# A change to a kernel

A Trainium2 kernel in raw Bass. Each change is traced through the code before it is run; then its result is given, and at the end why.

## The inputs

From the reference program:

~~~python
D_MODEL = 1024
BATCH = 1
SEQ = 256
DEPTH = 2
N_MIXERS = 2
N_ATTN_LAYERS = (DEPTH + 1) // 2
N_HGRN_LAYERS = DEPTH // 2
ATT_HEADS = 16
ATT_HEAD_DIM = 64
ATT_KV_HEADS = 2
Q_LORA_RANK = 256
IDX_HEADS = 8
IDX_DIM = 128
INDEX_TOPK = 256
Q_BLOCK = 128
ATT_KV_DIM = ATT_KV_HEADS * ATT_HEAD_DIM
ATT_IN_DIM = Q_LORA_RANK + 2 * ATT_KV_DIM + IDX_DIM + IDX_HEADS
HGRN_EXPAND = 128
HGRN_HEADS = D_MODEL // HGRN_EXPAND
HGRN_F_DIM = HGRN_HEADS * HGRN_EXPAND
HGRN_V_DIM = D_MODEL // HGRN_HEADS
HGRN_CHUNK = 64
HGRN_IN_DIM = 2 * HGRN_F_DIM + D_MODEL + D_MODEL
D_FF = -(-8 * D_MODEL // (3 * 256)) * 256
ROPE_THETA = 500000.0
ATT_ROT_DIM = ATT_HEAD_DIM // 4
IDX_ROT_DIM = IDX_DIM // 4
DEEPNORM_ALPHA = (2 * DEPTH) ** 0.25
DEEPNORM_BETA = (8 * DEPTH) ** -0.25
LN_EPS = 1e-5
RMS_EPS = 1e-6
DEPTH_2 = 1
CHUNK = 64
GLA_HEADS = 4
GLA_DK = 128
GLA_DV = 256
GLA_LOWRANK = 16
GLA_GATE_TEMP = 16.0
MLA_HEADS = 8
MLA_Q_LORA = 384
MLA_KV_LORA = 256
MLA_NOPE = 128
def setup_inputs(seed=0):
    out = dict(first_inputs(seed))
    for name, value in second_inputs(seed + 1).items():
        if name != "x":
            out[name + "_2"] = value
    return out
def setup_inputs(seed=0):
    import zlib
    import numpy as np
    out = dict(_drawn_inputs(seed))
    spreads = {}
    factors = {'att_g_cq': 7.5,
     'att_g_ik': 7.673,
     'att_b_ik': 8.0,
     'hgrn_g_norm': 7.647,
     'gla_norm_2': 27.536,
     'q_norm_2': 8.0,
     'kv_norm_2': 8.0,
     'b_gate_2': 8.0,
     'post_mix_norm_2': 3.307,
     'pre_ffn_norm_2': 3.423,
     'post_ffn_norm_2': 17.106,
     'b_a2_2': 3.976}
    for name, (base, spread) in spreads.items():
        noise = np.random.default_rng([zlib.crc32(name.encode()), seed]).standard_normal(out[name].shape)
        drawn = base * np.exp(spread * noise) if base else spread * noise
        out[name] = __import__('jax').numpy.asarray(drawn.astype(out[name].dtype))
    for name, factor in factors.items():
        out[name] = (out[name] * factor).astype(out[name].dtype)
    return out
~~~

## The kernel

This version passes the check below. Parts that the changes do not touch are left out, as marked.

~~~python
import math
import numpy as np
import concourse.bass as bass
from concourse import mybir
from contextlib import ExitStack
F32 = mybir.dt.float32
F32R = mybir.dt.float32r
BF16 = mybir.dt.bfloat16
I32 = mybir.dt.int32
ALU = mybir.AluOpType
ACT = mybir.ActivationFunctionType
AX = mybir.AxisListType
T = 256
D = 1024
P = 128
KD = D // P
DFF = -(-8 * D // (3 * 256)) * 256
NF = DFF // P
# ... lines 19 to 25 left out
MH, MN, MR, MV = 8, 128, 64, 128
QL2, KVL2 = 384, 256
CH = 64
NCH = T // CH
LEVELS = [128, 64, 32, 16, 8, 4, 2, 1]
MASKED = [0] + LEVELS[2:]
BIG = 1e30
NOT_CAUSAL, TAKEN = -3.0e38, -3.3e38
MAGIC = 1.5 * 2.0 ** 23
HX = [("f", 0), ("q", 0), ("g", 0), ("q", 1), ("f", 1), ("q", 2), ("g", 1), ("f", 2), ("q", 3), ("g", 2), ("f", 3), ("g", 3)]
# ... lines 36 to 41 stand in the diff
class Signal:
    def __init__(self, sem):
        self.sem, self.n, self.read = sem, 0, {}
    def up(self, k=1):
        self.n += k
        return k
    def now(self):
        return self.n
    def due(self, engine, k=1):
        self.read[id(engine)] = self.read.get(id(engine), 0) + k
        return self.read[id(engine)]
    def seen(self, engine):
        return self.read.get(id(engine), 0)
    def skip(self, engine, k):
        self.read[id(engine)] = self.read.get(id(engine), 0) + k
def weight_tiles(A):
    tiles, marks = [], {}
    def mark(name):
        marks[name] = len(tiles)
    def rows(w, a, b):
        return w[a * P:b * P].reshape(b - a, P, -1).transpose(1, 0, 2).reshape(P, -1)
    def columns(w, a, n):
        tiles.append(w.reshape(KD, P, -1)[:, :, a:a + n].transpose(1, 0, 2).reshape(P, -1))
    def column_blocks(name, w, a, count):
        mark(name)
        for j in range(count):
            columns(w, a + 256 * j, 256)
    def row_blocks(name, w):
        mark(name)
        for j in range(w.shape[0] // (2 * P)):
            tiles.append(rows(w, 2 * j, 2 * j + 2))
# ... lines 73 to 81 stand in the diff
    columns(w_att, 0, 256)
    tiles.append(np.concatenate([keys, np.zeros((P, TW - KD * IW), keys.dtype)], axis=1))
    tiles.append(rows(A["att_w_iq"][0], 0, 2))
    columns(w_att, 256, 256)
    tiles.append(rows(A["att_w_uq"][0], 0, 2))
    row_blocks("wo", A["att_w_o"][0])
    ffn("ffn0", A["ffn_w_gate"][0], A["ffn_w_up"][0], A["ffn_w_down"][0])
    w_h = A["hgrn_w_in"][0]
    row_blocks("hi", w_h[:, 2 * D:3 * D])
    mark("hx")
    for kind, j in HX:
# ... lines 93 to 106 left out
    column_blocks("gate", A["w_gate_2"][0], 0, 8)
    mark("uq")
    KQ, HR = QL2 // P, MR // 2
    uq = A["w_uq_2"][0].reshape(KQ, P, MH, MN + MR)
    def padded(x):
        return np.concatenate([x, np.zeros((P, TW - x.shape[1]), x.dtype)], axis=1)
    tiles.append(padded(np.concatenate(
        [uq[k, :, :, MN + x * HR:MN + (x + 1) * HR].reshape(P, -1) for k in range(KQ) for x in range(2)], axis=1)))
    for j in range(2):
        tiles.append(padded(np.concatenate([uq[k, :, 4 * j:4 * j + 4, 0:MN].reshape(P, -1) for k in range(KQ)], axis=1)))
    mark("ukv")
    for j in range(2):
        tiles.append(A["w_ukv_2"][0].reshape(2, P, -1)[:, :, j * 1024:(j + 1) * 1024].transpose(1, 0, 2).reshape(P, -1))
# ... lines 120 to 124 left out
    return np.stack(tiles), marks
def constants(A):
    inv24, inv_t = A.pop("inv24"), A.pop("inv_t")
    vectors = np.concatenate([np.asarray(A.pop(n)).reshape(-1, P) for n in (
        "b_gate_2", "hgrn_lb_logits", "b_a2_2", "gla_norm_2", "q_norm_2", "kv_norm_2", "hgrn_g_norm", "att_g_cq")])
    spread = [np.broadcast_to(np.asarray(A.pop(n)).reshape(1, -1), (P, P)) for n in ("att_g_ik", "att_b_ik")]
    return np.concatenate([vectors.T, *spread, np.broadcast_to(inv24, (P, 24)), inv_t], axis=1)
# ... lines 132 to 134 left out
def build(nc, A, out, marks):
    ctx = ExitStack()
    at = [SCRATCH + 128]
    with ctx:
# ... lines 139 to 148 left out
        wh = sb("wh", [P, RING, ROW], F32R)
        until_line(0)
        with nc.sbuf_tensor("stage", [P, RING, ROW], F32) as stage:
            pass
        wl = sb("wl", [P, RING, ROW], F32R)
        def tile_of(ring_of, n, a=0, b=TW):
            return ring_of[:, n % RING, SHIFT[n] + a:SHIFT[n] + b]
        x_res = sb("x_res", [P, 2, D])
        until_line(0)
        xh = sb("xh", [P, KD, T], F32R)
        xl = sb("xl", [P, KD, T], F32R)
        ident = sb("ident", [P, P])
# ... lines 161 to 178 left out
        with ExitStack() as placed:
# ... lines 180 to 182 left out
            oh, ol, mixed_l, lat_h = inside("oh", KD), inside("ol", KD), inside("mixed_l", KD), inside("lat_h", 5)
            placed.enter_context(nc.sbuf_tensor("below_lat_l", [P, 18080 - 13568], F32))
            lat_l = inside("lat_l", 5)
        hh = sb("hh", [P, NF, T], F32R)
        hl = sb("hl", [P, NF, T], F32R)
# ... lines 188 to 199 left out
        above = 2 * NF * T
        r = cut(above, KD, T)
        silu_g, hp = cut(above, 2, 2, 256), cut(above + 1024, 2, 2, 256)
# ... lines 203 to 205 left out
        qt, iqt = cut(4096, KD, T), cut(6144, KD, T)
# ... lines 207 to 211 left out
        x_raw = cut(0, KD, T)
# ... lines 213 to 234 left out
        gates, sg, gv = cut(0, 16, T), cut(4096, KD, T), cut(6144, 2, D)
# ... lines 236 to 243 left out
        qn, kn, vm, rr = cut(6144, KD, T), cut(8192, KD, T), cut(10240, 2, D), cut(13728, 4, T)
# ... lines 245 to 248 left out
        ps = ctx.enter_context(nc.psum_tensor("ps", [P, 8, 512], F32))
# ... lines 250 to 253 left out
        hi_done, lo_done, used = sem("hi_done"), sem("lo_done"), sem("used")
# ... lines 255 to 262 left out
        gu_ps, tp_ps, hh_done, v0_ps = signals("gu_ps tp_ps hh_done v0_ps")
# ... lines 264 to 276 left out
        s_done, h_mul, h_ready = signals("s_done h_mul h_ready")
# ... lines 278 to 281 left out
        b2_d, b2_a, ha_ps, ha_done, z_ps, z_done, nz_done, sp_done, gb_done, kdec_e, gqh_done, gates_done = signals(
            "b2_d b2_a ha_ps ha_done z_ps z_done nz_done sp_done gb_done kdec_e gqh_done gates_done")
        ga_ps, ga_at, go_ps, go_sq, go_mean, go_rs, ya_done, g_normed = signals(
            "ga_ps ga_at go_ps go_sq go_mean go_rs ya_done g_normed")
        lat_scaled, kx_done, lat_ps, lat_hi, lat_lo, krot_done, kp_done, kn_ps, m_a, m_d = signals(
            "lat_scaled kx_done lat_ps lat_hi lat_lo krot_done kp_done kn_ps m_a m_d")
        ml_ps, ml_read, mx_done, mp_done, mt_ps, mt_done, mo_ps, mo_done, mf_ps, oh_up, ol_up = signals(
            "ml_ps ml_read mx_done mp_done mt_ps mt_done mo_ps mo_done mf_ps oh_up ol_up")
        FIRST = dict(marks)
# ... lines 291 to 297 stand in the diff
        KQ = QL2 // P
        HR = MR // 2
        come = [16 * (n // RING + 1) for n in tiles]
        def load(sp, n):
            if n >= RING:
                sp.wait_ge(used, n - RING + 1)
            if n == 1:
                sp.dma_start(tile_of(stage, 1, 0, KD * IW), A["tiles"][1, :, 0:KD * IW]).then_inc(stage_in[1], 16)
                return
            sp.dma_start(tile_of(stage, n), A["tiles"][n]).then_inc(stage_in[ring(n)], 16)
        def ring(n):
            return n % RING
        def hi(act, n):
            act.wait_ge(stage_in[ring(n)], come[n])
            part = (0, KD * IW if n == 1 else TW)
            nc.scalar.activation(tile_of(wh, n, *part), tile_of(stage, n, *part), ACT.Copy).then_inc(hi_done, 1)
        def lo(pool, n):
            pool.wait_ge(hi_done, n + 1)
            nc.gpsimd.tensor_tensor(tile_of(wl, n), tile_of(stage, n), tile_of(wh, n).bitcast(F32), ALU.subtract
            ).then_inc(lo_done, 1)
        his = [1]
        def hi_until(act, n):
            while his[0] <= min(n, len(tiles) - 1):
                hi(act, his[0])
                his[0] += 1
        V = nc.vector
        mm = nc.tensor.matmul
        def mm3(out_, lhs, rhs, start, stop, skip=False):
            (lh, ll), (rh, rl) = lhs, rhs
            mm(out_, lh, rh, start=start, stop=False, skip_group_check=skip)
            mm(out_, lh, rl, start=False, stop=False, skip_group_check=skip)
            return mm(out_, ll, rh, start=False, stop=stop, skip_group_check=skip)
        def low_ready(pe, n):
            if n == 1:
                pe.wait_ge(first_lo.sem, 5)
            else:
                pe.wait_ge(lo_done, n - 1)
        def tile_a(pe, n, b, kt=KD, width=256, m_cols=(0, 128), x0=0, done=True, fresh=None, src=None, only=None):
            low_ready(pe, n)
            high, low = src or (xh, xl)
            for m, c in enumerate(m_cols):
                if only not in (None, m):
                    continue
                for k in range(kt):
# ... lines 342 to 344 left out
                    last = mm3(ps[:, b + m // 2, m % 2 * T:(m % 2 + 1) * T],
                               (tile_of(wh, n, o, o + P), tile_of(wl, n, o, o + P)), (high[:, x0 + k, :], low[:, x0 + k, :]),
                               k == 0, k == kt - 1)
            if done:
                last.then_inc(used, 1)
            return last
        def tile_b(pe, n, outs, kt=KD, width=256, cols=256, done=True, fresh=None):
            low_ready(pe, n)
            for t, c, out_ in outs:
                x = slice(t * P, (t + 1) * P)
                for k in range(kt):
# ... lines 356 to 358 left out
                    last = mm3(out_, (xh[:, k, x], xl[:, k, x]),
                               (tile_of(wh, n, o, o + cols), tile_of(wl, n, o, o + cols)), k == 0, k == kt - 1)
            if done:
                last.then_inc(used, 1)
            return last
        def rows_t(pe, n, t, bank, k_hi, k_lo, start, stop, src=None, halves=(0, 1)):
            low_ready(pe, n)
            x = slice(t * P, (t + 1) * P)
            high, low = src or (xh, xl)
            for c in halves:
                for k in range(2):
                    o = k * D + c * 512
                    last = mm3(ps[:, bank + c, :], (high[:, k_hi + k, x], low[:, k_lo + k, x]),
                               (tile_of(wh, n, o, o + 512), tile_of(wl, n, o, o + 512)), start and k == 0, stop and k == 1, skip=True)
            return last
        def setup_pool(pool):
            nc.gpsimd.memset(ident[:], 0.0).then_inc(pool_step.sem, pool_step.up())
            pool.wait_ge(pool_step.sem, pool_step.now())
            nc.gpsimd.affine_select(out=ident[:], in_=ident[:], compare_op=ALU.not_equal, fill=1.0, base=0,
# ... lines 378 to 390 left out
            nc.gpsimd.affine_select(out=causal, in_=causal, compare_op=ALU.is_ge, fill=NOT_CAUSAL, base=0,
                                    pattern=[[-1, P]], channel_multiplier=1)
            nc.gpsimd.memset(eps[:, 1:2], RMS_EPS).then_inc(consts.sem, consts.up())
        def setup_pool2(pool):
            nc.gpsimd.iota(row_i, [[0, CH]], base=0, channel_multiplier=1)
            nc.gpsimd.iota(col_i, [[1, CH]], base=0, channel_multiplier=0).then_inc(numbers.sem, numbers.up())
# ... lines 397 to 408 left out
        for bits in (8, 8, 8):
            unit = 2.0 ** (math.floor(math.log2(left)) - bits + 1)
            TURN.append(math.floor(left / unit) * unit)
            left -= TURN[-1]
        TURN.append(left)
        def step(dve, ins):
            ins.then_inc(dve_step.sem, dve_step.up())
            dve.wait_ge(dve_step.sem, dve_step.now())
        def reduce_angles(dve, x, n, y, width):
# ... lines 418 to 421 left out
            step(dve, V.tensor_scalar(n, n, MAGIC, MAGIC, ALU.add, ALU.subtract))
# ... lines 423 to 451 left out
        def setup_dve2(dve):
# ... lines 453 to 455 left out
            V.tensor_tensor(lb_x[:, 8:16], l1, top, ALU.subtract).then_inc(lb_in.sem, lb_in.up())
# ... lines 457 to 498 left out
            V.tensor_tensor(lb, lb, lb_x[:, 0:8], ALU.subtract).then_inc(dve_step.sem, dve_step.up())
# ... lines 500 to 503 left out
        def bank2(b):
            return ps[:, b, :].rearrange("p (k t) -> p k t", k=2)
        def bank4(b):
            return ps[:, b, :].rearrange("p (k n) -> p k n", k=4)
        def setup_x_act(act):
# ... lines 509 to 511 left out
            for c in range(4):
                nc.scalar.activation(two(xh, c), two(x_raw, c), ACT.Copy).then_inc(xh_done.sem, xh_done.up())
            act.wait_ge(stage_in[0], 16)
            for c in range(4):
                part = (c * QUARTER, (c + 1) * QUARTER)
                ins = nc.scalar.activation(tile_of(wh, 0, *part), tile_of(stage, 0, *part), ACT.Copy)
                if c < 3:
                    ins.then_inc(first_hi.sem, first_hi.up())
                else:
                    ins.then_inc(hi_done, 1)
# ... lines 522 to 560 left out
        def dsa_pe(pe):
# ... lines 562 to 571 left out
            last.then_inc(used, 1)
# ... lines 573 to 579 left out
            last.then_inc(used, 1)
# ... lines 581 to 617 left out
            query(2, 0, (4, 5)).then_inc(used, 1)
# ... lines 619 to 643 left out
            keys_part(1, range(KD)).then_inc(used, 1)
            pe.wait_ge(scored.sem, 2)
            query(4, 0, (1, 3)).then_inc(q_ps.sem, q_ps.up())
            query(4, 1, (6, 7)).then_inc(used, 1)
# ... lines 648 to 687 left out
            for j in range(4):
                rows_t(pe, t_wo + j, 1, 6, 2 * j, 2 * j, j == 0, j == 3).then_inc(used, 1)
                if j == 2:
                    flip_pe(pe, 0, 4, x_res)
        def attend_pe(pe, pairs, logits, weighted, warm=0):
# ... lines 693 to 702 left out
            for i in range(pairs):
# ... lines 704 to 707 left out
                if i >= 1:
                    pe.wait_ge(pts_done.sem, pts_done.seen(pe) + 1)
# ... lines 710 to 718 left out
        def attend_act(act, pairs, scale, outputs):
            def exps(i):
                act.wait_ge(nmx_ready.sem, nmx_ready.due(act))
                for e in range(2):
                    for t, (c0, c1) in enumerate(((0, P), (P, 3 * P))):
                        at = 8 + 8 * (i % 2) + 2 * e + t
                        x = lg[i % 3][:, e, c0:c1]
                        ins = nc.scalar.activation(x, x, ACT.Exp, bias=small[:, at + 4:at + 5], scale=scale,
                                                   accum_out=small[:, 16 + at:17 + at])
                ins.then_inc(p_ready.sem, p_ready.up())
# ... lines 729 to 741 left out
        def attend_dve(dve, pairs, scale, bias, outputs):
            def masked(i):
                dve.wait_ge(lg_ps.sem, lg_ps.due(dve))
                x = lg[i % 3]
                if i >= 3:
                    dve.wait_ge(pt_ps.sem, pt_ps.seen(dve) + i - 2)
# ... lines 748 to 759 left out
            def normalised(i):
# ... lines 761 to 764 left out
                for e in range(2):
                    for t, (c0, c1) in enumerate(((0, P), (P, 3 * P))):
                        x = lg[i % 3][:, e, c0:c1]
                        w = at + 4 + 2 * e + t
                        ins = V.tensor_scalar(x, x, small[:, w:w + 1], None, ALU.mult)
                ins.then_inc(pn_ready.sem, pn_ready.up())
# ... lines 771 to 784 left out
        def dsa_act(act):
            act.wait_ge(consts.sem, consts.due(act, 2))
            act.wait_ge(used, 1)
# ... lines 788 to 824 left out
            for c, b in enumerate((1, 3, 6, 7)):
                act.wait_ge(ix_ps.sem, ix_ps.due(act))
                nc.scalar.activation(two(relus[1], c), bank2(b), ACT.Relu).then_inc(relu_done.sem, relu_done.up())
# ... lines 828 to 836 left out
            act.wait_ge(used, 4)
            nc.scalar.activation(kr, bank2(2), ACT.Copy).then_inc(kr_done.sem, kr_done.up())
# ... lines 839 to 858 left out
            for c in range(4):
                act.wait_ge(qt_ps.sem, qt_ps.due(act))
                nc.scalar.activation(two(qt, c), bank2(Q_BANK[c]), ACT.Copy).then_inc(qt_done.sem, qt_done.up())
# ... lines 862 to 866 left out
        def dsa_dve(dve):
# ... lines 868 to 873 left out
            dve.wait_ge(used, 2)
# ... lines 875 to 909 left out
            dve.wait_ge(used, 3)
# ... lines 911 to 951 left out
            dve.wait_ge(used, 5)
# ... lines 953 to 958 left out
            def outputs(i):
                V.tensor_tensor(xl[:, i, :], ps[:, 6 + i % 2, 0:T], xh[:, i, :].bitcast(F32), ALU.subtract
                ).then_inc(x_ready.sem, x_ready.up())
            attend_dve(dve, HEADS // 2, HD ** -0.5, sbias[:], outputs)
        def dsa_pool(pool):
# ... lines 964 to 974 left out
            gp.tensor_tensor(lo_, m[0], m[1], ALU.subtract)
# ... lines 976 to 985 left out
        def load_gain(act, slot, row):
            nc.scalar.dma_start(gain[slot], row.partition_broadcast(P)).then_inc(gains_in, 16)
        def flip_pe(pe, t, bank, src):
            for b in range(2):
                pe.wait_ge(xn_ready.sem, xn_ready.due(pe))
                for k in range(4):
                    c = (4 * b + k) * P
                    last = nc.tensor.transpose(ps[:, bank + b, k * P:(k + 1) * P], src[:, t, c:c + P], ident[:])
                last.then_inc(xt_ps.sem, xt_ps.up())
        def flip_act(act, t, bank):
            for b in range(2):
                act.wait_ge(xt_ps.sem, xt_ps.due(act))
                nc.scalar.activation(xh[:, 4 * b:4 * b + 4, t * P:(t + 1) * P], bank4(bank + b), ACT.Copy
                ).then_inc(xh_done.sem, xh_done.up())
        def flip_dve(dve, t, bank):
            for b in range(2):
                dve.wait_ge(xh_done.sem, xh_done.due(dve))
                to, of = (w[:, 4 * b:4 * b + 4, t * P:(t + 1) * P] for w in (xl, xh))
                V.tensor_tensor(to, bank4(bank + b), of.bitcast(F32), ALU.subtract
# ... lines 1005 to 1024 left out
        def layer_norm_dve(dve, t, bank, g, b_, gains, done):
# ... lines 1026 to 1033 left out
            V.scalar_tensor_tensor(out=y, in0=y, scalar=mean_of(t), in1=wide(gain[g]), op0=ALU.subtract, op1=ALU.mult
# ... lines 1035 to 1056 left out
        def pre_act(act, t, bank):
# ... lines 1058 to 1067 left out
            for b in range(2):
                nc.scalar.activation(ps[:, bank + b, :], x_res[:, t, b * 512:(b + 1) * 512], ACT.Copy,
                                     scale=stat[:, 36 + t:37 + t]).then_inc(h2_ready.sem, h2_ready.up())
        def pre_dve(dve, t, bank, g):
            for b in range(2):
                c = slice(b * 512, (b + 1) * 512)
                dve.wait_ge(h2_ready.sem, h2_ready.due(dve))
                V.tensor_tensor(hs[:, t, c], ps[:, bank + b, :], gain[g][:, c], ALU.mult
                ).then_inc(xn_ready.sem, xn_ready.up())
        def arrived(dve, t, base):
            if t == 0:
                dve.wait_ge(y0_ps.sem, y0_ps.due(dve))
            else:
# ... lines 1081 to 1087 stand in the diff
                p, h = (n - base) // 2, (n - base) % 2
                low_ready(pe, n)
                x = slice(t * P, (t + 1) * P)
                for k in part:
                    o = k * 512
                    last = mm3(ps[:, pair_bank(G, p, t), :], (xh[:, 4 * h + k, x], xl[:, 4 * h + k, x]),
                               (tile_of(wh, n, o, o + 512), tile_of(wl, n, o, o + 512)), h + k == 0, h == 1 and k == 3, skip=True)
# ... lines 1095 to 1107 stand in the diff
                if i == after:
                    product(base + i, 0, range(0, 2))
                    flip(pe)
                    last = product(base + i, 0, range(2, 4))
                else:
                    last = product(base + i, 0)
                if i % 2:
                    last.then_inc(gu_ps.sem, gu_ps.up())
                if i == 2 and after is None:
                    flip(pe)
            for i in range(4):
                if i < 2:
                    pe.wait_ge(x_ready.sem, x_ready.due(pe))
# ... lines 1121 to 1147 stand in the diff
            for j in range(PAIRS - 4, PAIRS):
                if src is hs and j == PAIRS - 1:
                    down(j, 1, (0,))
                    flip_pe(pe, 0, G + 2, src)
                    down(j, 1, (1,)).then_inc(used, 1)
                elif src is None and j == PAIRS - 1:
                    down(j, 1, (0,)).then_inc(y1_ps.sem, y1_ps.up())
                    down(j, 1, (1,)).then_inc(used, 1)
                else:
                    down(j, 1).then_inc(used, 1)
                if src is x_res and j == PAIRS - 2:
                    flip_pe(pe, 0, G + 2, src)
            h_mul.skip(pe, 2 * PAIRS)
            h_ready.skip(pe, PAIRS)
# ... lines 1162 to 1205 stand in the diff
        def level_bank(h):
            return 0 if h >= 6 else 4
        def at_c():
            return ps[:, 3, 0:2 * CH].rearrange("p (i t) -> p i t", i=2)
        def hgrn_pe(pe):
            for j in range(4):
                if j < 2:
                    pe.wait_ge(x_ready.sem, x_ready.due(pe))
                last = rows_t(pe, t_hi + j, 0, 4, 2 * j, 2 * j, j == 0, j == 3)
# ... lines 1215 to 1217 left out
            for j in range(4):
                if j < 2:
                    pe.wait_ge(x_ready.sem, x_ready.due(pe))
                rows_t(pe, t_hi + j, 1, 6, 2 * j, 2 * j, j == 0, j == 3).then_inc(used, 1)
            def f_tile(j):
                if j:
                    pe.wait_ge(grown.sem, 7 * (j - 1) + 1)
                tile_a(pe, t_hx + HX.index(("f", j)), 0)
            def x_tile(n):
# ... lines 1227 to 1230 left out
                if kind == "q":
                    tile_a(pe, t_hx + HX.index((kind, j)), b)
                else:
                    tile_b(pe, t_hx + HX.index((kind, j)), [(t, 0, ps[:, b, t * T:(t + 1) * T]) for t in range(2)])
# ... lines 1235 to 1276 left out
            def turn(j):
                pe.wait_ge(normed.sem, j + 1)
                for e in range(2):
                    for t in range(2):
                        last = nc.tensor.transpose(ps[:, TURNED[j], e * T + t * P:e * T + (t + 1) * P],
                                                   hgate[:, j, t, e * P:(e + 1) * P], ident[:])
                last.then_inc(xt_ps.sem, xt_ps.up())
# ... lines 1284 to 1306 left out
            turn(0)
# ... lines 1308 to 1313 left out
            turn(1)
# ... lines 1315 to 1318 left out
            turn(2)
            out_rows(1, 0, (1,))
            turn(3)
# ... lines 1322 to 1325 left out
            for j in range(4):
                out_rows(j, 1).then_inc(used, 1)
# ... lines 1328 to 1338 left out
        def hgrn_act(act):
# ... lines 1340 to 1342 left out
            def sigmoid(n, source, to, done):
                if n < t_hwo - 1:
                    hi_until(act, n + 4)
                act.wait_ge(used, n + 1)
# ... lines 1347 to 1351 left out
            def f_gate(j):
                sigmoid(t_hx + HX.index(("f", j)), ps[:, 0, :], ps[:, 0, :], act_step)
                act.wait_ge(act_step.sem, act_step.now())
                for e in range(2):
                    x = ps[:, 0, e * T:(e + 1) * T]
                    h = 2 * j + e
                    ins = nc.scalar.activation(x, x, ACT.Identity, bias=lb[:, h:h + 1], scale=one_lb[:, h:h + 1])
                ins.then_inc(f_sig.sem, f_sig.up())
            def x_gate(n):
                sigmoid(t_hx + HX.index(HX_X[n]), ps[:, 1 + n % 2, :], sig[:, n % 2, :], x_sig)
            def carries(j):
                for l in range(1, 8):
# ... lines 1364 to 1369 left out
                    nc.scalar.activation(carry(l, d), carry(l - 1, d), ACT.Copy).then_inc(carried.sem, carried.up())
            def crossing(h):
                act.wait_ge(levels_ps.sem, h + 1)
                nc.scalar.activation(at_h[:, h % 2, 2, :], ps[:, 7, 0:P], ACT.Copy)
                nc.scalar.activation(at_h[0:CH, h % 2, 0:2, CH:P], ps[0:CH, 7, P:2 * P].rearrange("p (i t) -> p i t", i=2),
                                     ACT.Copy).then_inc(cross_ready.sem, cross_ready.up())
# ... lines 1376 to 1380 left out
            def squares(h):
                act.wait_ge(av_ps.sem, h + 1)
                for t in range(2):
                    at = h % 4 * 2 + t
                    ins = nc.scalar.activation(o_sq[:, h % 2 * 2 + t, :], ps[:, 6, h % 2 * T + t * P:h % 2 * T + (t + 1) * P],
                                               ACT.Square, accum_out=small[:, at:at + 1])
                ins.then_inc(squared.sem, squared.up())
# ... lines 1388 to 1441 left out
        def hgrn_dve(dve):
            V.memset(at_h, 0.0).then_inc(dve_step.sem, dve_step.up())
            for t in range(2):
                if t == 0:
                    dve.wait_ge(v0_ps.sem, v0_ps.due(dve))
                else:
                    dve.wait_ge(used, t_hi + 4)
# ... lines 1449 to 1492 left out
            def norm(j):
                dve.wait_ge(hg_rs.sem, j + 1)
                dve.wait_ge(x_done.sem, HX_X.index(("g", j)) + 1)
                for e in range(2):
                    for t in range(2):
                        x = hgate[:, j, t, e * P:(e + 1) * P]
                        at = 16 + j % 2 * 4 + 2 * e + t
                        ins = V.scalar_tensor_tensor(out=x, in0=ps[:, 6, e * T + t * P:e * T + (t + 1) * P],
                                                     scalar=small[:, at:at + 1], in1=x, op0=ALU.mult, op1=ALU.mult)
                ins.then_inc(normed.sem, normed.up())
            def lowers(j):
                dve.wait_ge(xh_done.sem, xh_done.due(dve))
                V.scalar_tensor_tensor(out=two(xl, j), in0=bank2(TURNED[j]), scalar=gt[:, 43:44], in1=two(xh, j).bitcast(F32),
                                       op0=ALU.mult, op1=ALU.subtract).then_inc(x_ready.sem, x_ready.up())
# ... lines 1507 to 1557 left out
        def layer_norms_dve(dve, last, banks, g, gains, pre=None):
# ... lines 1559 to 1564 left out
        def gla_pe(pe, flip):
# ... lines 1566 to 1613 left out
            def gate(j):
# ... lines 1615 to 1652 left out
        def latents(act):
            for i, (c0, c1) in enumerate(((GLR, GLR + QL2), (GLR + QL2, GLR + QL2 + KVL2))):
# ... lines 1655 to 1665 left out
                for t in range(2):
                    ins = nc.scalar.activation(tk[:, t, c0:c1], tk[:, t, c0:c1], ACT.Copy,
                                               scale=small[:, 4 + 2 * i + t:5 + 2 * i + t])
            ins.then_inc(lat_scaled.sem, lat_scaled.up())
        def gla_act(act):
            for o in range(GATES_AT):
                n = t_rest + o
                hi_until(act, n + 4)
                if o == 5:
                    act.wait_ge(z_ps.sem, z_ps.due(act))
                    act.wait_ge(b2_d.sem, 3)
                    for h in range(GH):
                        ins = nc.scalar.activation(z[:, h * T:(h + 1) * T],
                                                   ps[:, 5 + h // 2, h % 2 * T:(h % 2 + 1) * T],
                                                   ACT.Identity, bias=gt[:, 32 + h:33 + h])
                    ins.then_inc(z_done.sem, z_done.up())
# ... lines 1682 to 1684 left out
                act.wait_ge(used, n + 1)
# ... lines 1686 to 1690 left out
                elif j < 4:
                    nc.scalar.activation(gk[:, 2 * j - 4:2 * j - 2, :], b, ACT.Copy).then_inc(b2_a.sem, b2_a.up())
                else:
                    nc.scalar.activation(two(sg, j - 4), b, ACT.Silu).then_inc(b2_a.sem, b2_a.up())
# ... lines 1695 to 1699 left out
                if o == 8:
                    act.wait_ge(lat_ps.sem, lat_ps.due(act))
                    for m in range(5):
                        ins = nc.scalar.activation(lat_h[:, m, :], ps[:, 4 + m // 2, m % 2 * T:(m % 2 + 1) * T], ACT.Copy,
                                                   scale=gt[:, 38 + m:39 + m])
                    ins.then_inc(lat_hi.sem, lat_hi.up())
# ... lines 1706 to 1711 left out
            def gate(j):
                hi_until(act, t_gate + j + 4)
                act.wait_ge(used, t_gate + j + 1)
                for k in range(2):
                    m = 2 * j + k
                    ins = nc.scalar.activation(gates[:, m, :], bank2(j % 3)[:, k, :], ACT.Exp, scale=-1.0,
                                               bias=gt[:, m:m + 1])
                ins.then_inc(b2_a.sem, b2_a.up())
# ... lines 1720 to 1736 left out
            def uppers(h):
                act.wait_ge(xt_done.sem, xt_done.due(act))
                nc.scalar.activation(two(xh, h), two(sg, h), ACT.Copy).then_inc(nh_done.sem, nh_done.up())
# ... lines 1740 to 1754 left out
        def turned(dve, done, to, x1, x2, cos, sin):
# ... lines 1756 to 1762 left out
        def gla_dve(dve):
            for o in range(B2_D):
                dve.wait_ge(used, t_rest + o + 1)
# ... lines 1766 to 1775 left out
            for t in range(2):
                for x in range(2):
                    c = GLR + QL2 + KVL2 + x * HR
                    ins = V.tensor_copy(kx[:, t, x, :].rearrange("p (a b) -> p a b", a=4),
                                        tk[:, t, c:c + HR].unsqueeze(1).to_broadcast([P, 4, HR]))
            ins.then_inc(kx_done.sem, kx_done.up())
# ... lines 1782 to 1794 left out
            for m in range(5):
                ins = V.scalar_tensor_tensor(out=lat_l[:, m, :], in0=ps[:, 4 + m // 2, m % 2 * T:(m % 2 + 1) * T],
                                             scalar=gt[:, 38 + m:39 + m], in1=lat_h[:, m, :].bitcast(F32),
                                             op0=ALU.mult, op1=ALU.subtract)
            ins.then_inc(lat_lo.sem, lat_lo.up())
# ... lines 1800 to 1833 left out
            for h in range(GH):
# ... lines 1835 to 1841 left out
                for j in range(2):
                    ins = V.scalar_tensor_tensor(out=sg[:, 2 * h + j, :], in0=y[:, j, :], scalar=gt[:, 36 + j:37 + j],
                                                 in1=sg[:, 2 * h + j, :], op0=ALU.mult, op1=ALU.mult)
                ins.then_inc(xt_done.sem, xt_done.up())
                dve.wait_ge(xt_done.sem, xt_done.now())
        def mla_pe(pe):
# ... lines 1848 to 1853 left out
            def keys_values(j, kb, vb, keys_free, values_free):
# ... lines 1855 to 1866 left out
                last.then_inc(used, 1)
# ... lines 1868 to 1957 left out
            for j in range(3):
                rows_t(pe, t_out + j, 1, 2, 2 * j, 2 * j, j == 0, False, (hh, mixed_l)).then_inc(used, 1)
# ... lines 1960 to 1962 left out
            rows_t(pe, t_out + j, 1, 2, 2 * j, 2 * j, False, True, (hh, mixed_l), (1,)).then_inc(used, 1)
        def mla_act(act):
            def latent_copy(to, n, b, made=None):
                if made is None:
                    act.wait_ge(used, n + 1)
# ... lines 1968 to 1978 left out
            def exps(i):
# ... lines 1980 to 1984 left out
                for e in range(2):
                    for t, (c0, c1) in enumerate(((0, P), (P, 3 * P))):
                        k = at + 4 + 2 * e + t
                        x = lgm[i % 3][:, e, c0:c1]
                        ins = nc.scalar.activation(x, x, ACT.Exp, bias=small[:, k:k + 1], scale=(MN + MR) ** -0.5,
                                                   accum_out=small[:, k + 4:k + 5])
                ins.then_inc(mp_done.sem, mp_done.up())
            def weights_turned(i):
                act.wait_ge(mt_ps.sem, i + 1)
                nc.scalar.activation(ptm[:, i % 2, :, :], ps[:, 4:6, 0:3 * P], ACT.Copy).then_inc(mt_done.sem, mt_done.up())
            def uppers(i):
                act.wait_ge(mf_ps.sem, i + 1)
                nc.scalar.activation(two(oh, i), bank2(7), ACT.Copy).then_inc(oh_up.sem, oh_up.up())
# ... lines 1998 to 2017 left out
            for c in range(4):
                act.wait_ge(xt_done.sem, xt_done.due(act))
                nc.scalar.activation(two(hh, c), bank2(4 + c), ACT.Copy).then_inc(xh_done.sem, xh_done.up())
                if c:
                    hi_until(act, t_out + min(1 + c, 3))
        def mla_dve(dve):
            dve.wait_ge(used, t_uq + 1)
# ... lines 2025 to 2030 left out
            for h in range(MH):
                j, a = h // 4, slice(h % 4 * HR, (h % 4 + 1) * HR)
                for x, (y, op) in enumerate(((x1, ALU.subtract), (x2, ALU.add))):
                    to = (2 * (h % 2) + x) * HR
                    ins = V.tensor_tensor(rr[to:to + HR, h // 2, :], y[a, j, :], rs[a, x, j, :], op)
            ins.then_inc(m_d.sem, m_d.up())
            dve.wait_ge(nx_ready.sem, 4)
            step(dve, V.memset(kp, 0.0))
            for e in range(2):
                for x in range(2):
                    a = slice((2 * e + x) * HR, (2 * e + x + 1) * HR)
                    ins = V.tensor_copy(kp[a, e, :], krot[a, x, :])
            ins.then_inc(kp_done.sem, kp_done.up())
            for j, vb in enumerate((4, 6)):
                dve.wait_ge(used, t_ukv + j + 1)
                for t in range(2):
                    ins = V.tensor_copy(vm[:, t, j * 512:(j + 1) * 512], ps[:, vb + t, :])
                ins.then_inc(m_d.sem, m_d.up())
# ... lines 2049 to 2060 left out
            def normalised(i):
# ... lines 2062 to 2065 left out
                for e in range(2):
                    for t in range(2):
                        k = 16 + 12 * i + 2 * e + t
                        ins = V.tensor_scalar(otm[:, i % 2, t, e * P:(e + 1) * P], ps[:, 6, t * T + e * P:t * T + (e + 1) * P],
                                              small[:, k:k + 1], None, ALU.mult)
                ins.then_inc(mo_done.sem, mo_done.up())
            def lowers(i):
                dve.wait_ge(oh_up.sem, i + 1)
                V.tensor_tensor(two(ol, i), bank2(7), two(oh, i).bitcast(F32), ALU.subtract).then_inc(ol_up.sem, ol_up.up())
            def gated(c):
                dve.wait_ge(used, t_gwo + c + 1)
                if c == 0:
                    dve.wait_ge(gates_done.sem, 2)
                V.tensor_tensor(two(gates, c), bank2(2 + c % 2), two(gates, c), ALU.mult).then_inc(ya_done.sem, ya_done.up())
# ... lines 2080 to 2096 left out
            for c in range(5):
                if c < 4:
                    dve.wait_ge(used, t_mwo + c + 1)
# ... lines 2100 to 2104 left out
                if c:
                    dve.wait_ge(xh_done.sem, xh_done.due(dve))
                    V.tensor_tensor(two(mixed_l, c - 1), bank2(3 + c), two(hh, c - 1).bitcast(F32),
                                    ALU.subtract).then_inc(x_ready.sem, x_ready.up())
# ... lines 2109 to 2116 left out
        def finish_dve(dve):
# ... lines 2118 to 2127 left out
            dve.wait_ge(used, len(tiles))
# ... lines 2129 to 2244 left out
    arrays["tiles"], marks = weight_tiles({k: np.asarray(arrays.pop(k)) for k in TILED})
# ... lines 2246 to 2254 left out
~~~

## The check

Each version is built for the chip and then run in the instruction-level simulator with its race detector on. The run must end, and the outputs must be finite and agree with the reference within bounds. A version can fail by a data race, a semaphore race, a deadlock, NaN or inf, wrong values, a read of memory that it has not written, or a refusal by the build. The simulator fills memory that was never written with NaN and refuses most reads of bytes that still belong to an earlier tile. The race detector takes semaphore waits and drains, with what follows from them, as order. Queue order serves between TensorE's matmuls and transposes, except in the row-tile case below; on another engine it does not order a compute instruction's write after an earlier compute instruction's read, whatever the distance. It also counts as data races, when nothing orders them, two engines on one PSUM bank and 32-partition quadrant, reads included; two matmuls from different row tiles of one tiling mode into one bank and quadrant; and two Pool instructions in which different Q7 cores both read or both write the same 16 partitions, the cores being counted from each operand's start partition. A wait on an engine's compute instruction covers its earlier compute instructions. Most reads of SBUF or PSUM bytes last written under another tensor's name are refused, padding included.

## Change 1, to the kernel above

~~~diff
--- before.py
+++ after.py
@@ -36,6 +36,7 @@
 HX_X = [x for x in HX if x[0] != "f"]
 IW = ID + IH
 RING = 6
+BY_TOKEN = 2
 SCRATCH, LINE = 8192, 512
 TW = 2048
 ROW = TW + 128
@@ -73,9 +74,12 @@
     def ffn(name, gate, up, down):
         mark(name)
         both = np.stack([gate.reshape(KD, P, NF // 2, 256), up.reshape(KD, P, NF // 2, 256)], axis=3)
-        for p in range(NF // 2):
+        for p in range(BY_TOKEN):
             for h in range(2):
                 tiles.append(both[4 * h:4 * h + 4, :, p].transpose(1, 0, 2, 3).reshape(P, -1))
+        one = np.stack([gate.reshape(KD, P, NF, P), up.reshape(KD, P, NF, P)], axis=3)
+        for f in range(2 * BY_TOKEN, NF):
+            tiles.append(one[:, :, f].transpose(1, 0, 2, 3).reshape(P, -1))
         row_blocks(name + "_down", down)
     w_att = A["att_w_in"][0]
     keys = w_att.reshape(KD, P, -1)[:, :, 512:648].transpose(1, 0, 2).reshape(P, -1)
@@ -291,7 +295,8 @@
         t_wo, t_ffn0, t_hi, t_hx, t_hwo, t_ffn1 = (FIRST[k] for k in ("wo", "ffn0", "hi", "hx", "hwo", "ffn1"))
         t_rest, t_gv, t_gq, t_gk, t_gg, t_gate, t_uq, t_ukv, t_gwo, t_mwo, t_out, t_ffn2 = (FIRST[k] for k in (
             "rest", "gv", "gq", "gk", "gg", "gate", "uq", "ukv", "gwo", "mwo", "out", "ffn2"))
-        stationary = {0, *(t_hx + i for i, (x, j) in enumerate(HX) if x != "g"), *range(t_gq, t_ukv), *range(t_gwo, t_out)}
+        stationary = {0, *(t_hx + i for i, (x, j) in enumerate(HX) if x != "g"), *range(t_gq, t_ukv), *range(t_gwo, t_out),
+                      *(base + f for base in (t_ffn0, t_ffn1, t_ffn2) for f in range(2 * BY_TOKEN, NF))}
         moving = {1, 3, *(t_hx + i for i, (x, j) in enumerate(HX) if x == "g"), *range(t_rest, t_gq)}
         SHIFT = [16 if n in stationary else 48 if n in moving else 0 for n in range(FIRST["end"])]
         tiles = range(FIRST["end"])
@@ -1081,7 +1086,9 @@
                 dve.wait_ge(used, base)
         PAIRS = NF // 2
         def pair_bank(G, p, t):
-            return G + 2 * (p % 2) + t
+            return G + 2 * p + t
+        def slot(x, f):
+            return x[:, f // 2 % 2, f % 2, :]
         def ffn_pe(pe, base, G, TP, flip, src=None, after=None):
             mul, ready = h_mul.seen(pe), h_ready.seen(pe)
             def product(n, t, part=range(4)):
@@ -1095,13 +1102,21 @@
                 return last
             def turn(p):
                 pe.wait_ge(h_mul.sem, mul + 2 * p + 2)
-                if p >= 2:
-                    pe.wait_ge(h_ready.sem, ready + p - 1)
                 for f in range(2):
                     for t in range(2):
                         o = (2 * f + t) * P
-                        last = nc.tensor.transpose(ps[:, TP + p % 2, o:o + P], hp[:, p % 2, t, f * P:(f + 1) * P], ident[:])
+                        last = nc.tensor.transpose(ps[:, TP + p, o:o + P], hp[:, p, t, f * P:(f + 1) * P], ident[:])
                 last.then_inc(tp_ps.sem, tp_ps.up())
+            def hidden(f):
+                n = base + f
+                low_ready(pe, n)
+                pe.wait_ge(h_mul.sem, mul + f - 3)
+                for m in range(2):
+                    for k in range(KD):
+                        o = k * 256 + m * P
+                        last = mm3(ps[:, G + f % 4, m * T:(m + 1) * T], (tile_of(wh, n, o, o + P), tile_of(wl, n, o, o + P)),
+                                   (xh[:, k, :], xl[:, k, :]), k == 0, k == KD - 1)
+                last.then_inc(used, 1)
             for i in range(4):
                 if i < 2:
                     pe.wait_ge(x_ready.sem, x_ready.due(pe))
@@ -1121,27 +1136,20 @@
                 product(base + i, 1).then_inc(used, 1)
                 if i == 2:
                     turn(0)
-            for p in range(2, PAIRS):
-                n = base + 2 * p
-                pe.wait_ge(h_mul.sem, mul + 2 * p - 3)
-                product(n, 0)
-                pe.wait_ge(h_mul.sem, mul + 2 * p - 2)
-                product(n, 1).then_inc(used, 1)
-                product(n + 1, 0).then_inc(gu_ps.sem, gu_ps.up())
-                product(n + 1, 1).then_inc(used, 1)
-                turn(p - 1)
+            for f in range(2 * BY_TOKEN, NF):
+                hidden(f)
+                if f == 2 * BY_TOKEN:
+                    turn(BY_TOKEN - 1)
             def down(j, t, halves=(0, 1)):
                 pe.wait_ge(h_ready.sem, ready + j + 1)
                 return rows_t(pe, base + NF + j, t, G + 2 - 2 * t, 2 * j, 2 * j, j == 0, j == PAIRS - 1, (hh, hl), halves)
             for j in range(PAIRS - 4):
                 if j == 0:
-                    pe.wait_ge(h_mul.sem, mul + 2 * PAIRS - 2)
+                    pe.wait_ge(h_mul.sem, mul + NF - 2)
                 down(j, 0)
                 if j == 0:
-                    pe.wait_ge(h_mul.sem, mul + 2 * PAIRS)
+                    pe.wait_ge(h_mul.sem, mul + NF)
                 down(j, 1).then_inc(used, 1)
-                if j == 0:
-                    turn(PAIRS - 1)
             for j in range(PAIRS - 4, PAIRS):
                 last = down(j, 0)
             last.then_inc(y0_ps.sem, y0_ps.up())
@@ -1162,44 +1170,67 @@
         def ffn_act(act, base, TP, G):
             nc.scalar.preload_act_table(ACT.Silu)
             mul = h_mul.seen(act)
-            def round_up(p):
+            def turned_up(p):
                 act.wait_ge(tp_ps.sem, tp_ps.due(act))
-                nc.scalar.activation(hh[:, 2 * p:2 * p + 2, :], bank2(TP + p % 2), ACT.Copy
-                ).then_inc(hh_done.sem, hh_done.up())
-            for p in range(PAIRS):
+                nc.scalar.activation(hh[:, 2 * p:2 * p + 2, :], bank2(TP + p), ACT.Copy).then_inc(hh_done.sem, hh_done.up())
+            def block_up(f):
+                act.wait_ge(h_mul.sem, mul + f + 1)
+                nc.scalar.activation(hh[:, f, :], slot(hp, f), ACT.Copy).then_inc(hh_done.sem, hh_done.up())
+            for p in range(BY_TOKEN):
                 n = base + 2 * p
                 for t in range(2):
                     if t == 0:
                         act.wait_ge(gu_ps.sem, gu_ps.due(act))
                     else:
                         act.wait_ge(used, n + 2)
-                    if p >= 2:
-                        act.wait_ge(h_mul.sem, mul + 2 * p - 3 + t)
-                    nc.scalar.activation(silu_g[:, p % 2, t, :], ps[:, pair_bank(G, p, t), 0:256], ACT.Silu
+                    nc.scalar.activation(silu_g[:, p, t, :], ps[:, pair_bank(G, p, t), 0:256], ACT.Silu
                     ).then_inc(s_done.sem, s_done.up())
                     hi_until(act, n + 5 + t)
                 if p >= 1:
-                    round_up(p - 1)
-            nc.scalar.preload_act_table_set("natural_log_exp_and_others")
-            round_up(PAIRS - 1)
+                    turned_up(p - 1)
+            for f in range(2 * BY_TOKEN, NF):
+                act.wait_ge(used, base + f + 1)
+                act.wait_ge(h_mul.sem, mul + f - 3)
+                nc.scalar.activation(slot(silu_g, f), ps[:, G + f % 4, 0:T], ACT.Silu).then_inc(s_done.sem, s_done.up())
+                if f == NF - 1:
+                    nc.scalar.preload_act_table_set("natural_log_exp_and_others")
+                if f == 2 * BY_TOKEN + 1:
+                    turned_up(BY_TOKEN - 1)
+                if f > 2 * BY_TOKEN:
+                    block_up(f - 1)
+                hi_until(act, base + f + 5)
+            block_up(NF - 1)
             h_mul.skip(act, 2 * PAIRS)
         def ffn_dve(dve, base, TP, G):
-            def low(p):
+            turned = tp_ps.seen(dve)
+            def turned_low(p):
                 dve.wait_ge(hh_done.sem, hh_done.due(dve))
-                V.tensor_tensor(hl[:, 2 * p:2 * p + 2, :], bank2(TP + p % 2), hh[:, 2 * p:2 * p + 2, :].bitcast(F32),
+                V.tensor_tensor(hl[:, 2 * p:2 * p + 2, :], bank2(TP + p), hh[:, 2 * p:2 * p + 2, :].bitcast(F32),
                                 ALU.subtract).then_inc(h_ready.sem, h_ready.up())
-            turned = tp_ps.seen(dve)
-            for p in range(PAIRS):
-                if p >= 2:
-                    dve.wait_ge(tp_ps.sem, turned + p - 1)
+            def block_low(f):
+                dve.wait_ge(hh_done.sem, hh_done.due(dve))
+                ins = V.tensor_tensor(hl[:, f, :], slot(hp, f), hh[:, f, :].bitcast(F32), ALU.subtract)
+                if f % 2:
+                    ins.then_inc(h_ready.sem, h_ready.up())
+            for p in range(BY_TOKEN):
                 for t in range(2):
                     dve.wait_ge(s_done.sem, s_done.due(dve))
-                    V.tensor_tensor(hp[:, p % 2, t, :], silu_g[:, p % 2, t, :], ps[:, pair_bank(G, p, t), 256:512], ALU.mult
+                    V.tensor_tensor(hp[:, p, t, :], silu_g[:, p, t, :], ps[:, pair_bank(G, p, t), 256:512], ALU.mult
                     ).then_inc(h_mul.sem, h_mul.up())
                 if p >= 1:
-                    low(p - 1)
-            low(PAIRS - 1)
-            tp_ps.skip(dve, PAIRS)
+                    turned_low(p - 1)
+            for f in range(2 * BY_TOKEN, NF):
+                if f < 4 * BY_TOKEN:
+                    dve.wait_ge(tp_ps.sem, turned + f // 2 - BY_TOKEN + 1)
+                dve.wait_ge(s_done.sem, s_done.due(dve))
+                V.tensor_tensor(slot(hp, f), slot(silu_g, f), ps[:, G + f % 4, T:2 * T], ALU.mult
+                ).then_inc(h_mul.sem, h_mul.up())
+                if f == 2 * BY_TOKEN + 1:
+                    turned_low(BY_TOKEN - 1)
+                if f > 2 * BY_TOKEN:
+                    block_low(f - 1)
+            block_low(NF - 1)
+            tp_ps.skip(dve, BY_TOKEN)
         def flat(x):
             return x.rearrange("p a b -> p (a b)")
         TURNED = (2, 2, 0, 1)
~~~

### Trace

1. The diff, hunk by hunk.
 - `BY_TOKEN = 2` is new.
 - `ffn` tile packing: the first 2 pairs keep two half-K tiles each. Blocks f = 4..NF-1 become one full-K tile of gate and up columns.
 - `stationary`: SHIFT becomes 16 for the new tiles.
 - `pair_bank` loses its modulo, and `slot` indexes `silu_g`/`hp`.
 - `turn` loses its `h_ready` wait. `hidden(f)` writes bank G+f%4 and raises `used`.
 - The PE pair loop becomes `hidden` plus `turn(1)`, the `down` waits are restated, and `turn(PAIRS-1)` is gone.
 - `ffn_act`/`ffn_dve`: `turned_up`/`turned_low` handle pairs 0 and 1, and `block_up`/`block_low` read `hp` directly. They touch `s_done`, `h_mul`, `hh_done`, `h_ready` and `tp_ps`.

2. Sizes and packing. DFF = 11*256 = 2816, so NF = 22 and PAIRS = 11. Tiles: 2*2 + 18 = 22, so `base + NF + j` still names the down tiles. `one` has shape (8,128,22,2,128). `one[:, :, f]` transposed is (128,8,2,128), 2048 wide. Column `k*256 + m*P` is therefore gate (m=0) or up (m=1) of contraction block k, which is what `hidden` reads. With shift 16, 16+2048 fits in ROW = 2176. Stage, wh and wl all address through `tile_of`, so the same bytes are written and read.

3. Orientation. `mm3` takes weights as lhs and `xh[:, k, :]` as rhs, giving [128 features, 256 tokens]. `hh[:, f, :]` needs that layout. The transposed path produces it too, as `o = (2 * f + t) * P`. The three product terms are high*high, high*low and low*high, as before. Down block j reads hh 2j and 2j+1, matching blocks f = 2j, 2j+1.

4. Two groups share a bank in `hidden`: columns 0:256, then 256:512. Does the second start destroy the first? The Trainium skill (PSUM) says the start clears bits, not data, and the first group has already stopped at k=7. Each output is 256 fp32 within one bank. `tile_a` issues the same sequence without a skip flag. Closed.

5. PSUM reuse. By-token multiplies raise h_mul to mul+1..mul+4 for banks G, G+1, G+2, G+3. `hidden(4)` waits mul+1 (bank G), `hidden(5)` mul+2, `hidden(7)` mul+4, `hidden(8)` mul+5 (the multiply of f=4, bank G). `hidden(21)` waits mul+18, the multiply of f=17, bank G+1. Each multiply waits for its `s_done`, so the ACT read of the bank is covered too.

6. Down banks. `down(0,0)` writes G+2, G+3, last used by f=18 and f=19; mul+NF-2 = mul+20 is f=19's multiply. `down(0,1)` writes G, G+1, last used by f=20, 21, and waits mul+22. Closed.

7. Bank TP. `turn(0)` writes TP and `turn(1)` writes TP+1, once each per ffn, so the `h_ready` wait removed for p >= 2 had only served reuse. Earlier flips for token half 1 are finished before the `product(base + i, 1)` loop gets past its two `x_ready` waits. That also makes all of xh and xl ready for `hidden`.

8. Counts per ffn.
 - `gu_ps`: 2 up (i=1,3), 2 due on ACT.
 - `tp_ps`: 2 up, 2 due on ACT, skip BY_TOKEN on DVE.
 - `s_done`: 4+18 = 22 up, 22 due.
 - `h_mul`: 22 up, skip 2*PAIRS = 22.
 - `hh_done`: 2+18 = 20 up and 20 due, in the same order turned 0, turned 1, block 4, 5, ...
 - `h_ready`: turned_low gives 1 and 2, then odd f: f=5 gives 3, f=21 gives 11. `down(j)` waits j+1, and the skip is 11. `block_low(4)` has no increment, but `block_low(5)` follows it on DVE and covers it.

9. `silu_g` reuse. ACT writes slot f after mul+f-3. f=4 overwrites [0,0], read by the first multiply; f=6 overwrites [1,0], read by the third (mul+3); f=8 waits mul+5. All match.

10. `hp` against PE. f=4 and 5 overwrite hp[:,0], read by `turn(0)`; the wait is turned+2-2+1 = turned+1. f=6 and 7 wait turned+2, after `turn(1)`. From f=8 on PE no longer reads `hp`, so dropping that wait is sound.

11. `hp` against DVE's own read. `block_low(4)` reads slot [0,0] and the f=8 multiply on the same engine writes it. Queue order does not serve here, and `block_low(4)` signals nothing. Is there a chain? DVE order is mult 5, turned_low(1), block_low(4), mult 6, block_low(5), mult 7, block_low(6), mult 8. On ACT, `block_up(6)` sits in iteration 7 and waits mul+7, which is mult 6, and that wait covers `block_low(4)`. Silu 8 follows it on ACT, and DVE's mult 8 waits for silu 8's `s_done`. In general silu f follows `block_up(f-2)`, which waits for mult f-2, issued after `block_low(f-4)`. For f=21: mult 19 comes after `block_low(17)`. Ordered.

12. `hp` against the ACT read. `block_up(4)` runs in ACT iteration 5, before silu 8, so the same `s_done` covers it, as does the `hh_done` wait in `block_low(4)`. `block_up(f)` itself waits mul+f+1, exactly the multiply that writes the slot.

13. Deadlock walk. PE: second loop with `turn(0)` (needs mul+2), `hidden(4)` (mul+1), `turn(1)` (mul+4), `hidden(5)`. ACT: four silus, `turned_up(0)`, silu 4 (used base+5), silu 5 (used base+6), `turned_up(1)`, `block_up(4)` (mul+5). DVE: mult 4 needs tp_ps 1; mult 5; `turned_low(1)` needs the ACT copy, which needs `turn(1)`; then mult 6. At middle f=12, ACT waits for `hidden(12)`, which needs mult 8, and then `block_up(11)` needs mult 11. Mult 11 is preceded on DVE by `block_low(9)`, whose ACT copy came in iteration 10. No cycle.

14. Ring. By-token rounding reaches base+8. Iteration f rounds up to base+f+5, whose load needs used >= base+f, already met by the wait for base+f+1. `hidden(9)` needs tile base+9, rounded in iteration 4; `hidden(9)` also needs mult 5, a later point. The last iteration reaches base+26, as the old p=10 did (base+20+6). Wh reuse stays behind the load's `used` wait.

15. Operands. Multiply: one PSUM input and one SBUF input, allowed. `block_low`: two SBUF inputs both start at partition 0, so no quadrant mismatch. Block copies go to F32R `hh`, written by the same kind of Copy before. The table-set preload comes after the last Silu; the skill's ScalarE page lists copy as filler in every set.

16. After the ffn. `r` overlaps `silu_g` and `hp`, whose last readers are now ACT and DVE (blocks 20, 21). `down(10,0)` waits `h_ready` 11, which covers them before `y0_ps`. Printed consumers of the result come after that. No printed line writes `r` under that name.

17. Weighing. No fault emerges: counts, banks, layout and ring all balance. The riskiest new access is the multiply writing `slot(hp, f)` over DVE's own earlier read. It is closed by `act.wait_ge(h_mul.sem, mul + f + 1)` in `block_up`, together with the `s_done` wait. What remains open is omitted code that might depend on the old counts or timing. The forecast is a pass.

Verdict before the run: it passes the check (chance of passing: 88 in 100).

### Result

The version passed the check. It also gave the right result on a Trainium2 chip.

## Why change 1 passed

A near version failed with a data race:

~~~text
PsumBankConflict: PSUM bank conflict (core 0): Activation READ(ps) and the earlier PE WRITE(ps) both use PSUM bank 0, partitions 0-31, and nothing orders them: the earlier instruction is PE instruction #673 and engine Activation is only synchronized with PE instructions through #653.
Prior Instruction I-4377 :  PE Matmult out=[dt.float32@ps_set+256:[[4096, 128], [1, 256]]] in=[dt.float32r@xl_set+1536:[[2048, 128], [1, 256]], dt.float32r@wh_set+3856:[[13056, 128], [1, 128]]] start_tensor_calc=False stop_tensor_calc=False tile_size=(128, 128) tile_position=(0, 0) 
[cut]
~~~

From that version to this one:

~~~diff
--- before.py
+++ after.py
@@ -1117,6 +1117,4 @@
                         last = mm3(ps[:, G + f % 4, m * T:(m + 1) * T], (tile_of(wh, n, o, o + P), tile_of(wl, n, o, o + P)),
                                    (xh[:, k, :], xl[:, k, :]), k == 0, k == KD - 1)
-                    if m == 0:
-                        last.then_inc(gu_ps.sem, gu_ps.up())
                 last.then_inc(used, 1)
             for i in range(4):
@@ -1192,5 +1190,5 @@
                     turned_up(p - 1)
             for f in range(2 * BY_TOKEN, NF):
-                act.wait_ge(gu_ps.sem, gu_ps.due(act))
+                act.wait_ge(used, base + f + 1)
                 act.wait_ge(h_mul.sem, mul + f - 3)
                 nc.scalar.activation(slot(silu_g, f), ps[:, G + f % 4, 0:T], ACT.Silu).then_inc(s_done.sem, s_done.up())
@@ -1226,5 +1224,4 @@
                     dve.wait_ge(tp_ps.sem, turned + f // 2 - BY_TOKEN + 1)
                 dve.wait_ge(s_done.sem, s_done.due(dve))
-                dve.wait_ge(used, base + f + 1)
                 V.tensor_tensor(slot(hp, f), slot(silu_g, f), ps[:, G + f % 4, T:2 * T], ALU.mult
                 ).then_inc(h_mul.sem, h_mul.up())
~~~

The easiest place to break is the sharing of one PSUM bank by the two groups of `hidden(f)`. Gate fills columns 0:T of bank `G + f % 4`, then up fills T:2*T. ACT's silu reads only the gate half, but that read is safe only once the up matmuls are done. `act.wait_ge(used, base + f + 1)` ensures this, because `used` rises on the last up matmul. DVE's multiply inherits the order through `s_done`.

The near version raised `gu_ps` at `m == 0` and let ACT start on it. Its message fits exactly. The output `ps_set+256` is the up half of bank 0. The `xl_set+1536` operand is k=6, and `wh_set+3856` is one ring row (2176) plus shift 16 plus 6*256+128. That is the second of three terms at k=6, the 20th matmul after the gate group, and 653 + 20 = 673. ACT was therefore synchronized only through the last gate matmul.

The deciding rule is that two engines may not be in one bank and 32-partition quadrant unordered, even at disjoint columns. The message states it, and so does the Trainium skill's PSUM page, which reports such collisions as error 1004 on trn2. The near version's chip behaviour is not run. Its extra DVE wait on `used` protected the multiply, and became redundant once ACT waited on `used`.

The trace in hindsight. The forecast was right. Steps 5, 6 and 11 to 13 carried it: bank reuse, the `hp` chain and the deadlock walk recount correctly. The trace did not single out the gate read beside the up matmuls of the same bank. Step 4 asked only whether the second start destroys the first group, and step 13 mentions "silu 4 (used base+5)" only as part of the deadlock walk. The riskiest access was placed at `slot(hp, f)` instead, which is closed as stated. Step 7's claim about earlier flips and step 16 on `r` rest partly on left-out lines. The pass settles those doubts for the simulator, and the separate chip run gave the right result.

To carry over. When a change puts two matmul groups in one PSUM bank and quadrant, check that any other engine reading the first group's columns waits for the last matmul of the second group, or that TensorE waits for that read before it starts the second group, since the hazard goes by bank and quadrant and not by column.
